# A change to a kernel

A Trainium2 kernel in raw Bass. Each change is traced through the code before it is run; then its result is given, and at the end why.

## The inputs

From the reference program:

~~~python
D_MODEL = 1024
BATCH = 1
SEQ = 256
DEPTH = 2
N_A_LAYERS = DEPTH // 2
N_B_LAYERS = DEPTH - N_A_LAYERS
D_FF = 2816
CONV_WIDTH = 3
N_HEADS = 16
N_KV_GROUPS = 4
HEADS_PER_GROUP = N_HEADS // N_KV_GROUPS
HEAD_DIM = D_MODEL // N_HEADS
N_BRANCH = 3
CMP_BLOCK = 32
CMP_STRIDE = 16
CMP_HIDDEN = 2 * HEAD_DIM
SLC_BLOCK = 64
N_SELECT = 16
WINDOW = 512
Q_BLOCK = 128
N_BUCKETS = 32
MAX_EXACT = N_BUCKETS // 2
MAX_DISTANCE = 4096
EPS = 1e-6
NEG = -1e30
BIG = 1e30
QBLK = 128
NORM_EPS = 1e-6
ROPE_BASE = 10000.0
MAX_POS_OFFSET = 4096
A_HEADS = 8
A_HEAD_DIM = 64
IDX_HEADS = 4
IDX_DIM = 64
DSA_TOPK = 256
A_WIDTH = A_HEADS * A_HEAD_DIM
B_HEADS = 4
B_QK_DIM = 64
B_V_DIM = 128
RET_CHUNK = 128
B_WIDTH = B_HEADS * B_V_DIM
C_HEADS = 4
C_QK_DIM = 64
C_V_DIM = 128
C_WIDTH = C_HEADS * C_V_DIM
D_HEADS = 8
D_NOPE_DIM = 64
D_ROPE_DIM = 32
D_V_DIM = 64
D_Q_LORA = 256
D_KV_LORA = 128
D_WIDTH = D_HEADS * D_V_DIM
EVEN_MIX_WIDTH = A_WIDTH + B_WIDTH
EVEN_IN = sum(EVEN_WIDTHS)
def setup_inputs(seed=0):
    out = dict(first_inputs(seed))
    for name, value in second_inputs(seed + 1).items():
        if name != "x":
            out[name + "_2"] = value
    return out
def setup_inputs(seed=0):
    import zlib
    import numpy as np
    out = dict(_drawn_inputs(seed))
    spreads = {}
    factors = {'ffn2_norm': 3.116,
     'attn_q_norm': 7.746,
     'kv_norm': 5.181,
     'k_norm': 7.448,
     'cmp_pe_k': 4.583,
     'post_norm_2': 3.446,
     'diff_subln_2': 6.727,
     'mla_q_norm_2': 8.0,
     'mla_kv_norm_2': 8.0}
    for name, (base, spread) in spreads.items():
        noise = np.random.default_rng([zlib.crc32(name.encode()), seed]).standard_normal(out[name].shape)
        drawn = base * np.exp(spread * noise) if base else spread * noise
        out[name] = __import__('jax').numpy.asarray(drawn.astype(out[name].dtype))
    for name, factor in factors.items():
        out[name] = (out[name] * factor).astype(out[name].dtype)
    return out
~~~

## The kernel

This version passes the check below. Parts that the changes do not touch are left out, as marked.

~~~python
from contextlib import ExitStack
import numpy as np
import concourse.bass as bass
from concourse import mybir
F32 = mybir.dt.float32
F32R = mybir.dt.float32r
BF16 = mybir.dt.bfloat16
I32 = mybir.dt.int32
ALU = mybir.AluOpType
ACT = mybir.ActivationFunctionType
AX = mybir.AxisListType.X
P = 128
T = 256
D = 1024
KT = D // P
FF = 2816
FC = FF // P
# ... lines 18 to 24 left out
NC = 15
LAM_INIT = 0.8 - 0.6 * float(np.exp(-0.3))
SQRT_D = 0.125
PI_A, PI_B = 6.28125, 1.93500518798828125e-3
# ... lines 29 to 35 stand in the diff
BW = 383
G_FFN1_0, G_FFN1_1, G_MIX_0, G_MIX_1, G_FFN2_0, G_FFN2_1, G_PRE_0, G_PRE_1, G_POST_0, G_POST_1, G_KV = range(11)
def shape_constants():
    c = np.zeros((P, C_W), np.float32)
    i = np.arange(P)
    c[:, C_ID:C_ID + P] = np.eye(P)
    c[:, C_BLK:C_BLK + P] = (i[:, None] // 64 == i[None, :] // 64)
    c[:, C_ONE:C_ONE + P] = 1.0
    for m in range(P):
        lo = m % 64 < 32
        c[m + 32 if lo else m - 32, C_PB + m] = -1.0 if lo else 1.0
    for m in range(64, 96):
        lo = m < 80
        c[m + 16 if lo else m - 16, C_PD + m] = -1.0 if lo else 1.0
    k = np.arange(T)
    c[:, C_M:C_M + T] = np.where(k[None, :] <= P + i[:, None], 0.0, NEG)
    c[:, C_M + T:C_M + 384] = np.where(i[None, :] <= i[:, None], 0.0, NEG)
    for h in range(4):
# ... lines 54 to 56 left out
        c[:, C_DEC + 384 * h:C_DEC + 384 * h + T] = dec
        c[:, C_DEC + 384 * h + T:C_DEC + 384 * (h + 1)] = dec[:, :P]
# ... lines 59 to 74 left out
def build(nc, a, out):
    ctx = ExitStack()
    with ctx:
# ... lines 78 to 80 left out
        def S(name):
            if name not in sems:
                sems[name] = ctx.enter_context(nc.semaphore(name))
            return sems[name]
# ... lines 85 to 90 left out
        cst = sb("cst", [P, C_W])
# ... lines 92 to 94 left out
        onehot = sb("onehot", [33, 2 * EW])
        rb = sb("rb", [33, 16])
        vecs = arena[:, 11].rearrange("p (a b) -> p a b", a=2)
        par = sb("par", [P, 160])
# ... lines 99 to 107 left out
        posi = arena[:, 10].bitcast(I32)
        angles, turn = (arena[:, 8], arena[:, 12]), arena[:, 9]
        rope = sb("rope", [P, 4, T])
        eps = sb("eps", [P, 1])
        lut = sb("lut", [P, 1])
# ... lines 113 to 120 left out
        rln = sb("rln", [P, T])
# ... lines 122 to 132 left out
        bank = [ctx.enter_context(nc.psum_tensor(f"bank{i}", [P, 512], F32)) for i in range(8)]
# ... lines 134 to 148 left out
        frow = t384[:, :, :, :].rearrange("p a b c -> p (a b c)")
# ... lines 150 to 170 left out
        MIX = {"nsa": [qT[:, i] for i in range(8)],
# ... lines 172 to 175 left out
        w1s = (pbuf[:, :, :].rearrange("p a c -> p (a c)")[:, 0:16 * P].rearrange("p (j c) -> p j c", c=P),
# ... lines 177 to 240 left out
        PARAMS = []
        row = 0
        for w, n in (("ffn1_norm", 16), ("mix_norm", 16), ("ffn2_norm", 16), ("pre_norm_2", 16), ("post_norm_2", 16)):
            PARAMS.append((vecs[row:row + n, 0, :], a[w].rearrange("a (t p) -> (a t) p", p=P)))
            row += n
        PARAMS.append((vecs[80:88, 0, :], a["kv_norm"].rearrange("(t p) -> t p", p=P)))
        PARAMS.append((vecs[88:112, 0, :], a["conv_w"][0].rearrange("w (t p) -> (w t) p", p=P)))
        PARAMS.append((vecs[112:113, 0, :], a["diff_subln_2"]))
        PARAMS.append((vecs[113:115, 0, :], a["mla_q_norm_2"][0].rearrange("(t p) -> t p", p=P)))
        PARAMS.append((vecs[115:116, 0, :], a["mla_kv_norm_2"]))
        for half in range(2):
            c = slice(64 * half, 64 * half + 64)
            PARAMS.append((vecs[116:117, 0, c], a["attn_q_norm"]))
            PARAMS.append((vecs[117:120, 0, c], a["k_norm"]))
            PARAMS.append((w2k[:, c], a["cmp_w2_k"]))
# ... lines 256 to 262 stand in the diff
            wa, wb = Ring("a"), Ring("b")
            def load_in(f, i, u):
                wa.wait_free(sp, i, u)
                s = wa.slot(u)
                for g in range(2):
                    sp.dma_start(raw_a[:, s, :, g * P:(g + 1) * P], ffn_in[f][:, :, g, bass.ds(i * T + u * P, P)]
                                 ).then_inc(wa.loaded[s], 16)
# ... lines 270 to 285 stand in the diff
                wb.advance(FC)
            def load_conv():
                def load(i, u):
                    load_groups(i, u, 0, (0, 1))
                    sp.wait_ge(S("b_lo"), wb.n + u + 1 + 2 * i)
                    s = wb.slot(u)
                    sp.dma_start(raw_b[:, s], conv_out[:, bass.ds(i * 2 + u, 1), :].rearrange("p a c -> p (a c)")
                                 ).then_inc(wb.loaded[s], 16)
                    load_groups(i, u, 1, (2,))
                def load_groups(i, u, j, groups):
                    wa.wait_free(sp, 2 * i, 2 * u + j)
                    s = wa.slot(j)
                    for k, g in enumerate(groups):
                        sp.dma_start(raw_a[:, s, :, k * P:(k + 1) * P],
                                     conv_in[:, :, g, bass.ds(i * T + u * P, P)]).then_inc(wa.loaded[s], 16)
                chunks(sp, KT, load)
# ... lines 302 to 306 left out
            def load_a(dst, src):
                wa.wait_free(sp)
                s = wa.slot()
                sp.dma_start(dst(s), src).then_inc(wa.loaded[s], 16)
                wa.advance()
            def load_rows(w):
                v = kmaj(w)
                for c in range(KT):
                    sp.wait_ge(S("b_lo"), wb.n + 1)
                    s = wb.slot()
                    sp.dma_start(raw_b[:, s], v[:, c, :]).then_inc(wb.loaded[s], 16)
                    wb.advance()
            for tt in range(2):
                sp.dma_start(xn[:, tt, :], a["x"][0, tt * P:(tt + 1) * P, :]).then_inc(S("x_loaded"), 16)
# ... lines 321 to 330 stand in the diff
            load_cols(q_w, Q_COLS)
            load_ffn_first(3)
            load_rows(a["attn_w_o"][0])
            load_ffn(3)
            load_cols(even_w, EVEN_COLS)
            sp.wait_ge(S("rot_ready"), 1)
            sp.dma_start(uq, kmaj(a["mla_w_uq_2"][0])).then_inc(S("latent_w_loaded"), 16)
            sp.dma_start(ukv, a["mla_w_ukv_2"][0]).then_inc(S("latent_w_loaded"), 16)
# ... lines 339 to 341 left out
            for j in range(4):
                half, tt = j // 2, j % 2
                c = slice(half * 512, (half + 1) * 512)
                sp.wait_ge(S("y_copied"), j + 1)
                sp.dma_start(out[0, tt * P:(tt + 1) * P, c], xn[:, tt, c]).then_inc(S("y_stored"), 16)
            sp.wait_ge(S("y_stored"), 64)
            sp.wait_ge(S("bias_stored"), 128)
        def fm(chunk, dst, func=ACT.Copy):
            return (chunk, [("F", 0, lambda w: w[:, 0:P], P), ("F", T, lambda w: w[:, P:T], P)],
                    lambda act, b: act.activation(dst.rearrange("p t c -> p (t c)"), b[:, :], func))
        def nat(chunk, col, n, dst, func=ACT.Copy):
            return (chunk, [("N", T * tt, lambda w: w[:, col:col + n], tt) for tt in range(2)],
                    lambda act, b: act.activation(dst, b[:, :].rearrange("p (t c) -> p t c", t=2)[:, :, 0:n], func))
# ... lines 355 to 385 left out
        def nsa_units():
            units = []
            for pair in range(8):
                maps = []
                for h in (2 * pair, 2 * pair + 1):
# ... lines 391 to 397 left out
                    for br in range(2):
                        src = kT if (g % 2) * 64 == half else kS
# ... lines 400 to 446 left out
        def _(pe):
            wb = Ring("b")
            n = dict(rn=0, sq=0, sqn=0, pj=0, ffn=0, hid=0, sa=0, ps=0, res=4)
            mm = nc.tensor.matmul
            pe.sem_inc(wb.free, 2)
            def sum_squares(nacc, w, mat, src=None):
                src = sqs[:, :] if src is None else src
                n["sq"] += 1
                pe.wait_ge(S("sq_ready"), n["sq"])
                pe.wait_ge(S("rt_ready"), n["rn"])
# ... lines 457 to 461 left out
            def sum_residual():
                pe.wait_ge(S("rt_ready"), n["rn"])
# ... lines 464 to 473 left out
            def sum_pairs():
                n["ps"] += 2
                pe.wait_ge(S("pairs_ready"), n["ps"])
                pe.wait_ge(S("rt_ready"), n["rn"])
# ... lines 478 to 485 left out
            def mm3(dst, wh, wl, xh, xl, start, stop):
                mm(dst, wh, xh, start=start, stop=False)
                mm(dst, wh, xl, start=False, stop=False)
                return mm(dst, wl, xh, start=False, stop=stop)
            def open_bank(b):
                mm(bank[b][:, :], zero[:, 0:P], zero[:, :], start=True, stop=False)
            def close_bank(b):
                return mm(bank[b][:, :], zero[:, 0:P], zero[:, :], start=False, stop=True)
            def open_acc():
                for b in range(4):
                    mm(bank[b][:, :], zero[:, 0:P], zero[:, :], start=True, stop=False)
            def add_rows(i, u, xh, xl, chunks):
# ... lines 498 to 500 left out
                for o in range(KT):
                    c = slice(o * P, (o + 1) * P)
                    m = mm3(acc(o), wbh[:, s, c], wbl[:, s, c], xh, xl, False, False)
                    if o == KT - 1:
                        m.then_inc(wb.free, 1)
# ... lines 506 to 512 stand in the diff
                    pe.wait_ge(S("gs_ready"), n["ffn"] + u + 1 + 2 * i)
                    s, at = (n["sa"] + u) % 2, 4 + (n["ffn"] + u) % 2
                    b = bank[at]
                    if i is FIRST and u == 0:
                        for k in range(KT):
                            wait_hn(k)
                            if k == 0:
                                open_bank(at)
                            for g in range(2):
                                c = slice(g * P, (g + 1) * P)
                                mm3(b[:, g * T:(g + 1) * T], wah[:, s, k, c], wal[:, s, k, c],
                                    hnh[:, k, :], hnl[:, k, :], False, False)
                        close_bank(at).then_inc(S("gu_ready"), 1)
                        return
                    for g in range(2):
                        c = slice(g * P, (g + 1) * P)
                        for k in range(KT):
                            m = mm3(b[:, g * T:(g + 1) * T], wah[:, s, k, c], wal[:, s, k, c],
                                    hnh[:, k, :], hnl[:, k, :], k == 0, k == KT - 1)
                    m.then_inc(S("gu_ready"), 1)
                def down(i, u):
                    pe.wait_ge(S("hid_ready"), n["ffn"] + u + 3 + 2 * i)
                    hs = (n["hid"] + u) % 2
                    add_rows(i, u, hidh[:, hs, :], hidl[:, hs, :], FC)
# ... lines 537 to 542 stand in the diff
                n["res"] += 4
                for k in ("ffn", "hid", "sa"):
                    n[k] += FC
                wb.advance(FC)
            def conv():
                n["hn"] += 4
                def gates_in(i, u):
# ... lines 550 to 561 left out
                                    hnh[:, k, :], hnl[:, k, :], False, False)
                        close_bank(b).then_inc(S("bc_ready"), 1)
# ... lines 564 to 569 stand in the diff
                        for k in range(KT):
                            m = mm3(dst, wah[:, s, k, c], wal[:, s, k, c], hnh[:, k, :], hnl[:, k, :],
# ... lines 572 to 574 left out
                    m.then_inc(S("v_ready"), 1)
# ... lines 576 to 588 left out
            def project(name, between=lambda chunk: None):
                jobs = JOBS[name]
                for idx, (chunk, parts, _) in enumerate(jobs):
# ... lines 592 to 618 left out
            def attend(name, between=lambda st: None):
                maps = flat(name)
                M, m0_, u0_ = len(maps), MBASE[name], UBASE[name]
                for st in range(M + LAG + 1):
# ... lines 623 to 654 left out
                    if st >= LAG + 1:
# ... lines 656 to 665 left out
                        if m["kind"] == "full":
                            mm(o[row:row + dv, 0:T], m["v"][0], pt[:, 0:T], start=first, stop=False)
                            x = mm(o[row:row + dv, P:T], m["v"][1], pt[:, T:384], start=False, stop=last)
# ... lines 669 to 676 stand in the diff
                    for tt in range(2):
# ... lines 678 to 691 stand in the diff
            def kv_between(c):
                if c == 2:
                    for i in range(2):
                        for b in range(NC):
                            at = EW + 224 + P * i - 16 * b
                            x = mm(bank[1][:, (i * NC + b) * 16:(i * NC + b + 1) * 16], onehot[:, at:at + P], rb[:, :],
# ... lines 698 to 702 left out
            pe.wait_ge(S("cmp_w_loaded"), 32)
            for v in range(2):
                pe.wait_ge(S("blk_ready"), 8 * (v + 1))
                if v == 1:
                    pe.wait_ge(S("rt_ready"), n["rn"])
                for j in range(16):
                    x = mm(bank[7 - v][:, 0:60], w1s[v][:, j, :], blk[:, v, j, :], start=j == 0, stop=j == 15)
                x.then_inc(S("cmp_ready"), 1)
            ffn(sums=False)
# ... lines 712 to 740 left out
            def retention_scores(heads):
                for h in heads:
# ... lines 743 to 748 left out
                    mm(b[:, T:384], k[:, P:T], q[:, P:T], start=True, stop=True).then_inc(S("ret_s"), 1)
# ... lines 750 to 759 left out
            def even_between(c):
# ... lines 761 to 774 left out
                elif c == 7:
                    pe.wait_ge(S("pj_evac"), PJ["q"] + 7)
                    pe.wait_ge(S("rt_ready"), n["rn"])
# ... lines 778 to 796 left out
            def odd_between(c):
# ... lines 798 to 814 left out
                elif c == 6:
                    pe.wait_ge(S("rt_ready"), n["rn"])
# ... lines 817 to 829 left out
                elif c == 9:
                    for j in range(4):
                        pe.wait_ge(S("k96_evac"), j + 1)
                        mm(bank[j][0:96, :], cst[0:96, C_PD:C_PD + 96], q96[0:96, 2 * j:2 * j + 2, :],
# ... lines 834 to 850 left out
        def _(act):
            link = Link(act, "act_link")
# ... lines 853 to 862 stand in the diff
                act.activation(wah[:, s, :, 0:w], raw_a[:, wa.slot(u), :, 0:w], ACT.Copy).then_inc(S("a_hi"), 1)
            def hi_b(i=0, u=0):
# ... lines 865 to 867 left out
                act.activation(wbh[:, s], raw_b[:, s], ACT.Copy).then_inc(S("b_hi"), 1)
            def hi_first(kind, u):
                if kind == "ffn":
                    hi_a(2, T, 0, u)
                elif kind == "conv":
                    conv_hi(0, 0, u)
                else:
                    hi_a(1, COLS[kind][u][1], 0, u)
            def first_two(kind):
                for u in range(2):
                    hi_first(kind, u)
            def conv_hi(i, u, j):
                s, parts = wa.slot(j), 2 - j
                act.wait_ge(wa.loaded[s], wa.base[s] + 16 * parts * (u + 1) + 32 * parts * i)
                act.activation(wah[:, (n["sa"] + j) % 2, :, 0:parts * P], raw_a[:, s, :, 0:parts * P], ACT.Copy
                               ).then_inc(S("a_hi"), 1)
            def squares(srcs):
                dst = sqs[:, :]
                at = 0
                act.wait_ge(S("ss_ready"), n["rn"])
# ... lines 888 to 891 left out
            def take_root(w, inv):
                act.wait_ge(S("ss_ready"), n["rn"] + 1)
                act.wait_ge(S("rt_used"), n["rn"])
                act.activation(rt[:, 0:w], bank[6][:, 0:w], ACT.Sqrt, bias=eps[:, 0:1], scale=inv
                               ).then_inc(S("rt_ready"), 1)
# ... lines 897 to 901 left out
            def root_residual(src, wait):
                link(act.activation(lut[:, :], eps[:, :], ACT.Sqrt))
                act.wait_ge(S("ss_ready"), n["rn"])
# ... lines 905 to 908 left out
                act.wait_ge(S("ss_ready"), n["rn"] + 1)
                act.wait_ge(S("rt_used"), n["rn"])
                act.activation(rt[:, 0:T], bank[6][:, 0:T], ACT.Sqrt, bias=eps[:, 0:1], scale=1.0 / D
                               ).then_inc(S("rt_ready"), 1)
                n["rn"] += 1
# ... lines 914 to 918 left out
            def gained(g, j):
                for t in (2 * j, 2 * j + 1):
                    x = act.activation(hnh[:, t, :], hres[:, t, :], ACT.Copy, scale=gains[:, g, t:t + 1])
# ... lines 922 to 926 left out
            def deferred_norm(g):
                act.wait_ge(S("ss_ready"), n["rn"])
                for j in range(4):
                    act.wait_ge(S("res_ready"), 4 * n["res"] + 1 + j)
                    gained(g, j)
# ... lines 932 to 940 stand in the diff
                               ).then_inc(S("rt_ready"), 1)
                n["rn"] += 1
            def split_norm():
                act.wait_ge(S("pj_ready"), n["pj"])
                for j in range(4):
                    n["nf"] += 1
                    act.wait_ge(S("nf_ready"), n["nf"])
                    act.activation(hnh[:, 2 * j:2 * j + 2, :], sqm[:, 2 * j:2 * j + 2, :], ACT.Copy
                                   ).then_inc(S("hnh_ready"), 1)
            def ffn(after, sums=True, tasks={}):
                hi_b()
                def step(i, u, more_a=True, more_b=True, last=None):
                    gs = (n["ffn"] + u) % 2
                    act.wait_ge(S("gs_ready"), n["ffn"] + u + 3 + 2 * i)
                    act.activation(silu[:, gs, :], tmp[:, gs, 0:T], ACT.Silu).then_inc(S("silu_ready"), 1)
                    if more_a:
                        hi_a(2, T, i, u + 2)
                    if last is not None:
                        hi_first(after, last)
                    if more_b:
                        hi_b(i, u + 1)
                if sums:
                    act.wait_ge(S("gu_ready"), n["ffn"] + 1)
                    hi_a(2, T, 0, 2)
                    root_pairs()
                    link(act.activation(lut[:, :], eps[:, :], ACT.Silu))
                head = 2 + max(tasks, default=0) // 2 * 2
                for c in range(head):
                    step(c // 2, c % 2, more_a=c > 0 or not sums)
                    if c in tasks:
                        tasks[c]()
                with act.Fori(head // 2, FC // 2 - 1) as i:
                    for u in range(2):
                        step(i, u)
                n["sa"] += FC
                wa.advance(FC, 2)
                step(FC // 2 - 1, 0, False, True, 0)
                step(FC // 2 - 1, 1, False, False, 1)
                n["ffn"] += FC
                wb.advance(FC)
            def conv(after):
                hi_b()
                def step(i, u):
                    act.wait_ge(S("bc_ready"), u + 1 + 2 * i)
                    conv_hi(i, u + 1, 0)
                    act.wait_ge(S("v_ready"), u + 1 + 2 * i)
                    conv_hi(i, u + 1, 1)
                    hi_b(i, u + 1)
                act.wait_ge(S("bc_ready"), 1)
                conv_hi(0, 1, 0)
                act.wait_ge(S("v_ready"), 1)
# ... lines 992 to 994 left out
                step(0, 1)
                with act.Fori(1, KT // 2 - 1) as i:
                    for u in range(2):
                        step(i, u)
                step(KT // 2 - 1, 0)
                n["sa"] += 2 * KT
                conv_advance(wa)
# ... lines 1002 to 1009 stand in the diff
                    act.wait_ge(S("pj_ready"), n["pj"] + 1)
                    evac(act, bank[4 + n["pj"] % 2]).then_inc(S("pj_evac"), 1)
# ... lines 1012 to 1025 left out
            def attend(name, between=lambda st: None):
                maps = flat(name)
                M, m0_ = len(maps), MBASE[name]
                for st in range(M + LAG):
                    between(st)
                    if st >= LAG:
# ... lines 1032 to 1036 left out
                        if maps[st - LAG][0]["kind"] == "full":
                            x = act.activation(ptb[:, g % 2, :], b[:, 0:384], ACT.Copy)
                        else:
                            x = act.activation(ptb[0:NC, g % 2, 0:T], b[0:NC, 0:T], ACT.Copy)
                        x.then_inc(S("pt_copied"), 1)
                    if st < M:
# ... lines 1043 to 1045 left out
                        cuts = ((0, T, 1), (T, 384, 0)) if maps[st][0]["kind"] == "full" else \
                            ((0, NC, 0), (NC, 2 * NC, 1))
                        for lo, hi, i in cuts:
                            x = act.activation(pbuf[:, r, lo:hi], pbuf[:, r, lo:hi], ACT.Exp,
# ... lines 1050 to 1068 stand in the diff
                return [(x[:, 2 * j:2 * j + 2, :].rearrange("p t c -> p (t c)"), 512)]
            def kv_between(c):
                if c == 3:
                    act.wait_ge(S("bias_ready"), 1)
                    act.activation(tcmp[:, 0:480], bank[1][:, 0:480], ACT.Copy).then_inc(S("tcmp_copied"), 1)
# ... lines 1074 to 1079 left out
            first_two("ffn")
# ... lines 1081 to 1086 left out
            ffn("q", sums=False)
# ... lines 1088 to 1107 left out
            def even_between(c):
# ... lines 1109 to 1115 left out
                elif c in (7, 9):
                    for h in ((0, 1) if c == 7 else (2, 3)):
                        act.wait_ge(S("ret_o"), h + 1)
                        act.activation(bqk[:, h, :], bank[6 + h % 2][:, 0:T], ACT.Copy).then_inc(S("ret_out"), 1)
# ... lines 1120 to 1133 left out
            def odd_between(c):
# ... lines 1135 to 1142 left out
                elif c == 5:
                    for j in range(4):
                        act.wait_ge(S("q96_mm"), j + 1)
                        act.activation(q96[0:96, 2 * j:2 * j + 2, :].rearrange("p t c -> p (t c)"),
                                       bank[j][0:96, :], ACT.Copy).then_inc(S("q96_evac"), 1)
                elif c == 6:
                    act.wait_ge(S("mv_mm"), 1)
                    for tt in range(2):
                        act.activation(mv[:, tt, :], bank[6 + tt][:, :], ACT.Copy).then_inc(S("mv_evac"), 1)
                elif c == 7:
                    for j in range(4):
                        act.wait_ge(S("k96_mm"), j + 1)
                        act.activation(k96[0:64, 2 * j:2 * j + 2, :].rearrange("p t c -> p (t c)"),
                                       bank[j][0:64, :], ACT.Copy).then_inc(S("k96_evac"), 1)
# ... lines 1157 to 1171 left out
        def _(v):
            link = Link(v, "dve_link")
            n = dict(rn=0, ffn=0, hid=0, acc=0, sa=0, ra=0, gh=0, sqn=0)
            v.sem_inc(S("a_free"), 2)
            v.sem_inc(S("hid_ready"), 2)
            v.sem_inc(S("gs_ready"), 2)
            v.sem_inc(S("conv_ready"), 2)
            def inverse_root(w, dst=rstd):
                v.wait_ge(S("rt_ready"), n["rn"] + 1)
                link(v.reciprocal(dst[:, 0:w], rt[:, 0:w]))
                v.sem_inc(S("rt_used"), 1)
                n["rn"] += 1
# ... lines 1184 to 1193 left out
            def lo_a(w=T, i=0, u=0):
# ... lines 1195 to 1199 left out
                v.sem_inc(S("a_free"), 1)
            def lo_first(kind, u):
                lo_a(T if kind == "ffn" else (T, P)[u] if kind == "conv" else COLS[kind][u][1], 0, u)
            def first_two(kind):
                for u in range(2):
                    lo_first(kind, u)
# ... lines 1206 to 1255 left out
            def ffn(after, sums=True, tasks={}):
                if sums:
                    inverse_root(T, rln)
                def step(i, u, more=True):
                    hs, gs = (n["hid"] + u) % 2, (n["ffn"] + u) % 2
                    v.wait_ge(S("gu_ready"), n["ffn"] + u + 1 + 2 * i)
                    v.tensor_tensor(tmp[:, gs, :].rearrange("p (g c) -> p g c", g=2),
                                    bank[4 + gs][:, :].rearrange("p (g c) -> p g c", g=2),
                                    rln[:, None, :].to_broadcast([P, 2, T]), ALU.mult).then_inc(S("gs_ready"), 1)
                    v.wait_ge(S("silu_ready"), n["ffn"] + u + 1 + 2 * i)
                    link(v.tensor_tensor(hf[:, hs, :], silu[:, gs, :], tmp[:, gs, T:2 * T], ALU.mult))
                    v.wait_ge(wb_free, WB["n"] + u + 1 + 2 * i)
                    split(hidh[:, hs, :], hidl[:, hs, :], hf[:, hs, :]).then_inc(S("hid_ready"), 1)
                    if more:
                        lo_a(T, i, u + 2)
                head = max(tasks, default=-1) // 2 * 2 + 2
                for c in range(head):
                    step(c // 2, c % 2)
                    if c in tasks:
                        tasks[c]()
                base = link.n - 2 * head
                with v.Fori(head // 2, FC // 2 - 1) as i:
                    for u in range(2):
                        link.n = i * 4 + (base + 2 * u)
                        step(i, u)
                link.n = base + 2 * (FC - 2)
                advance_a(FC)
                step(FC // 2 - 1, 0, False)
                lo_first(after, 0)
                step(FC // 2 - 1, 1, False)
                n["ffn"] += FC
                n["hid"] += FC
                WB["n"] += FC
# ... lines 1289 to 1309 stand in the diff
                    for w in (1, 0):
                        link(v.scalar_tensor_tensor(y, ub[:, w:w + T], convw[:, w, bass.ds(c, 1)], y,
                                                    ALU.mult, ALU.add))
                    link(v.tensor_tensor(hf[:, hs, :], bank[b][:, 0:T], y, ALU.mult))
# ... lines 1314 to 1321 stand in the diff
                    v.wait_ge(S("a_hi"), at)
                    v.tensor_tensor(wal[:, s, :, 0:w], raw_a[:, (n["ra"] + j) % 2, :, 0:w],
# ... lines 1324 to 1331 stand in the diff
                link.n = base + 8 * (KT - 2)
                step(KT // 2 - 1, 0)
                advance_a(2 * KT)
                step(KT // 2 - 1, 1, False)
                n["hid"] += KT
                WB["n"] += KT
            def attend(name, between=lambda st: None):
                maps = flat(name)
                M, m0_, u0_ = len(maps), MBASE[name], UBASE[name]
                for st in range(M + LAG + 2):
# ... lines 1342 to 1363 left out
                    if 1 <= st <= M:
# ... lines 1365 to 1373 left out
                        lo, hi = (T, 384) if m["kind"] == "full" else (0, NC)
                        v.wait_ge(S("rs_ready"), g + 1)
                        v.tensor_scalar(pbuf[:, r, lo:hi], pbuf[:, r, lo:hi], rs[:, r, 0:1], None, ALU.mult
                                        ).then_inc(S("p0_scaled"), 1)
                    if st >= LAG + 2 and maps[st - LAG - 2][4]:
                        g, ui = m0_ + st - LAG - 2, maps[st - LAG - 2][1]
                        _, tile, gate = STAGES[name][ui]
                        dst = MIX[name][tile]
                        v.wait_ge(S("pv_done"), g + 1)
                        src = bank[4 + (u0_ + ui) % 2][:, 0:T]
                        if gate is None:
                            x = v.tensor_copy(dst, src)
                        else:
                            x = v.tensor_tensor(dst, src, gate, ALU.mult)
                        x.then_inc(S("o_evac"), 1)
                        if name != "odd" or tile >= 4:
                            v.wait_ge(S("o_evac"), u0_ + ui + 1)
                            last = split(hnh[:, tile, :], hnl[:, tile, :], dst)
                return last
            def mix_rest():
                for c in range(2, KT):
                    v.wait_ge(S("b_hi"), WB["n"] + c + 1)
                    v.tensor_tensor(wbl[:, c % 2], raw_b[:, c % 2], wbh[:, c % 2].bitcast(F32), ALU.subtract
                                    ).then_inc(S("b_lo"), 1)
# ... lines 1398 to 1417 stand in the diff
                link(v.tensor_scalar(turn[:, :], ang, 1.0 / (2 * np.pi), MAGIC, ALU.mult, ALU.add))
                link(v.tensor_scalar(turn[:, :], turn[:, :], -MAGIC, None, ALU.add))
                for part in (PI_A, PI_B, PI_C):
                    link(v.scalar_tensor_tensor(ang, turn[:, :], -part, ang, ALU.mult, ALU.add))
                link(v.tensor_scalar(ang, ang, float(np.float32(3.14159)), float(np.float32(-3.14159)),
                                     ALU.min, ALU.max))
                v.sem_inc(S("ang_ready"), 1)
            def cosines(i):
                v.wait_ge(S("sin_ready"), i + 1)
# ... lines 1427 to 1435 stand in the diff
            residual(1.0, G_FFN2_0)
            lo_first("ffn", 1)
            ffn("kv")
            residual(0.5)
            lo_first("kv", 1)
            norm(G_KV)
            v.tensor_copy(rln[:, :], rstd[:, 0:T])
            def kv_between(c):
                if c in (3, 5):
                    r = (c - 3) // 2
                    inverse_root(512)
# ... lines 1447 to 1449 left out
            v.sem_inc(S("kT_ready"), 1)
            for j in range(4):
                gained_lo(G_FFN1_1, j)
            first_two("ffn")
            ffn("q", sums=False)
            residual(0.5)
            lo_first("q", 1)
# ... lines 1457 to 1472 left out
            v.sem_inc(S("nsa_in"), 1)
# ... lines 1474 to 1487 left out
            def index_sums(heads):
                for h in heads:
# ... lines 1490 to 1497 left out
                    v.sem_inc(S("score_done"), 1)
# ... lines 1499 to 1504 left out
            def group_norm(j):
                inverse_root(512)
                r2 = bqk[:, 2 * j:2 * j + 2, :].rearrange("p t c -> p (t c)")
# ... lines 1508 to 1510 left out
            SPANS = {1: (0, T), 0: (T, P)}
            def best(tt, rounds):
                lo, w = SPANS[tt]
# ... lines 1514 to 1524 left out
            def even_between(c):
# ... lines 1526 to 1530 left out
                elif c == 3:
                    rotate(2)
                    rotate(3)
                    v.sem_inc(S("rot_ready"), 1)
# ... lines 1535 to 1547 left out
                elif c == 10:
                    v.wait_ge(S("gn_sum"), 1)
                    for j in range(2):
                        r2 = bqk[:, 2 * j:2 * j + 2, :].rearrange("p t c -> p (t c)")
                        link(v.scalar_tensor_tensor(r2, bank[2 + j][:, :], -1.0 / P, r2, ALU.mult, ALU.add))
                        v.sem_inc(S("gn_centered"), 1)
# ... lines 1554 to 1568 left out
            v.sem_inc(S("dsa_in"), 1)
# ... lines 1570 to 1582 left out
            def odd_between(c):
                if c == 0:
# ... lines 1585 to 1588 left out
                    v.sem_inc(S("lam_in"), 1)
# ... lines 1590 to 1599 left out
                elif c == 4:
                    v.wait_ge(S("dkr_swap"), 1)
                    link(v.tensor_tensor(tmp[r, 0, 0:T], bank[7][r, 0:T], rope[r, 3, :], ALU.mult))
                    v.sem_inc(S("dkr_turned"), 1)
# ... lines 1604 to 1617 left out
            v.sem_inc(S("odd_in"), 1)
            def c_norm(st):
                if st in (C_DONE - 3, C_DONE + 1):
                    v.wait_ge(S("o_evac"), UBASE["odd"] + (2 if st < C_DONE else 4))
                    v.sem_inc(S("c_out"), 1)
# ... lines 1623 to 1640 left out
        def _(g):
            g.sem_inc(S("b_lo"), 2)
            n = dict(hn=0, b=0, sa=0)
            def after_first_a(name):
                g.wait_ge(S("a_lo"), n["sa"] + 2)
                n["sa"] += {"ffn": FC, "conv": 2 * KT}[name]
# ... lines 1647 to 1661 left out
            g.memset(rb[32:33, :], 1.0).then_inc(S("rb_one"), 1)
            g.dma_start(onehot[:, :], a["onehot"]).then_inc(S("onehot_loaded"), 16)
            g.dma_start(rb[0:32, :], a["rel_bias"]).then_inc(S("onehot_loaded"), 16)
# ... lines 1665 to 1673 stand in the diff
                                frow[0:16, None, 0:BW].to_broadcast([16, 16, BW])).then_inc(S("bias_stored"), 16)
            n["b"] += FC
            after_first_a("conv")
            rows(KT)
            after_first_a("ffn")
            rows(FC)
            norm()
            n["sa"] += len(KV_COLS)
            g.wait_ge(S("pj_evac"), 2)
# ... lines 1683 to 1689 stand in the diff
                        src = raw if gr % 2 == b else raws
                        r = slice(64 * b, 64 * b + 64)
                        t = src[r, 2 * w + gr // 2]
# ... lines 1693 to 1699 left out
            def diagonals(u):
                for lo, w, off in ((0, T, 127), (T, P, 127 + P)):
                    g.dma_start(t384[:, u % 2, :, lo:lo + w],
# ... lines 1703 to 1709 left out
            def attend(name):
                for st, (m, ui, *_) in enumerate(flat(name)):
# ... lines 1712 to 1716 left out
                    lo, hi = (0, T) if m["kind"] == "full" else (NC, 2 * NC)
# ... lines 1718 to 1740 left out
def kernel(**inputs):
# ... lines 1742 to 1744 left out
    consts, onehot = shape_constants()
# ... lines 1746 to 1754 left out
~~~

## The check

Each version is built for the chip and then run in the instruction-level simulator with its race detector on. The run must end, and the outputs must be finite and agree with the reference within bounds. A version can fail by a data race, a semaphore race, a deadlock, NaN or inf, wrong values, a read of memory that it has not written, or a refusal by the build. The simulator fills memory that was never written with NaN and refuses most reads of bytes that still belong to an earlier tile.

## Change 1, to the kernel above

~~~diff
--- before.py
+++ after.py
@@ -29,7 +29,7 @@
 PI_C = 2 * np.pi - PI_A - PI_B
 MAGIC = 12582912.0
 FIRST = 0
-C_ID, C_BLK, C_PB, C_PD, C_ONE, C_M, C_DEC, C_FRB, C_FRD, C_PM = (
+C_ID, C_ONE, C_BLK, C_PB, C_PD, C_M, C_DEC, C_FRB, C_FRD, C_PM = (
     0, 128, 256, 384, 512, 640, 1024, 1024 + 4 * 384, 1025 + 4 * 384, 1026 + 4 * 384)
 C_W = C_PM + 1
 EW = 511
@@ -256,7 +256,7 @@
         for i, w in enumerate(("cmp_pe_k", "cmp_pe_v")):
             PARAMS.append((vecs[16 * i:16 * i + 16, 1, :], a[w].rearrange("(j b) d -> j (b d)", b=2)))
         PARAMS.append((w2v[:, :], a["cmp_w2_v"]))
-        NPAR = len(PARAMS)
+        NPAR, NGAIN = len(PARAMS), 6
         block = ctx.enter_context(nc.Block())
         @block.sync
         def _(sp):
@@ -270,16 +270,20 @@
             def load_ffn_first(f):
                 for u in range(2):
                     load_in(f, 0, u)
-            def load_ffn(f):
+            def load_ffn(f, extra={}):
                 def load_out(i, u):
                     sp.wait_ge(S("b_lo"), wb.n + u + 1 + 2 * i)
                     s = wb.slot(u)
                     sp.dma_start(raw_b[:, s], ffn_out[f][:, bass.ds(i * 2 + u, 1), :].rearrange("p a c -> p (a c)")
                                  ).then_inc(wb.loaded[s], 16)
-                with sp.Fori(0, FC // 2 - 1) as i:
-                    for u in range(2):
-                        load_out(i, u)
-                        load_in(f, i, u + 2)
+                cuts = [0] + sorted(extra) + [FC // 2 - 1]
+                for lo, hi in zip(cuts, cuts[1:]):
+                    if lo in extra:
+                        extra[lo]()
+                    with sp.Fori(lo, hi) as i:
+                        for u in range(2):
+                            load_out(i, u)
+                            load_in(f, i, u + 2)
                 for u in range(2):
                     load_out(FC // 2 - 1, u)
                 wa.advance(FC, 2)
@@ -321,10 +325,11 @@
             load_ffn_first(0)
             load_ffn(0)
             load_conv()
-            for v, w in enumerate(("cmp_w1_k", "cmp_w1_v")):
-                sp.dma_start(w1s[v], a[w].rearrange("(j p) c -> p j c", p=P)).then_inc(S("cmp_w_loaded"), 16)
+            def load_cmp(v):
+                sp.dma_start(w1s[v], a[("cmp_w1_k", "cmp_w1_v")[v]].rearrange("(j p) c -> p j c", p=P)
+                             ).then_inc(S("cmp_w_loaded"), 16)
             load_ffn_first(1)
-            load_ffn(1)
+            load_ffn(1, {3: lambda: load_cmp(0), 6: lambda: load_cmp(1)})
             load_cols(kv_w, KV_COLS)
             load_ffn_first(2)
             load_ffn(2)
@@ -506,7 +511,7 @@
                     if last and o % 2:
                         mm(bank[o // 2][:, :], zero[:, 0:P], zero[:, :], start=False, stop=True
                            ).then_inc(S("acc_ready"), 1)
-            def ffn(sums=True):
+            def ffn(sums=True, extra=lambda: None):
                 n["hn"] += 4
                 def up(i, u):
                     pe.wait_ge(S("a_lo"), n["sa"] + u + 1 + 2 * i)
@@ -537,6 +542,7 @@
                 def after_first():
                     if sums:
                         sum_pairs()
+                    extra()
                     pe.wait_ge(S("res_ready"), n["res"])
                     open_acc()
                 staged(pe, FC, up, down, after_first)
@@ -564,6 +570,8 @@
                     for g, dst in enumerate((bank[b][:, 0:T], bank[b][:, T:2 * T], bank[b + 1][:, 0:T])):
                         if i is FIRST and u == 0 and g < 2:
                             continue
+                        if g == 2 and u == 1:
+                            pe.wait_ge(S("rt_ready"), n["rn"])
                         if g != 1:
                             pe.wait_ge(S("a_lo"), n["sa"] + 2 * u + g // 2 + 1 + 4 * i)
                         s, c = (n["sa"] + g // 2) % 2, slice(g % 2 * P, g % 2 * P + P)
@@ -669,8 +677,13 @@
                         else:
                             x = mm(o[row:row + dv, 0:T], m["v"], pt[0:NC, 0:T], start=first, stop=last)
                         x.then_inc(S("pv_done"), 1)
+            pe.wait_ge(S("const_loaded"), 16)
+            pe.wait_ge(S("gains_loaded"), 16 * NGAIN)
+            pe.transpose(bank[6][:, 0:88], vecs[0:88, 0, :], cst[0:88, C_ID:C_ID + 88]).then_inc(S("par_turned"), 1)
+            pe.wait_ge(S("onehot_loaded"), 32)
+            pe.wait_ge(S("rb_one"), 1)
+            mm(bank[7][0:16, 0:EW], rb[:, :], onehot[:, 0:EW], start=True, stop=True).then_inc(S("rows_ready"), 1)
             pe.wait_ge(S("x_loaded"), 32)
-            pe.wait_ge(S("const_loaded"), 16)
             pe.wait_ge(S("zero_ready"), 1)
             for j in range(4):
                 for t in range(2):
@@ -678,14 +691,13 @@
                         x = pe.transpose(bank[j][:, t * T + tt * P:t * T + (tt + 1) * P],
                                          xn[:, tt, (2 * j + t) * P:(2 * j + t + 1) * P], ident)
                 x.then_inc(S("xt_ready"), 1)
-            pe.wait_ge(S("params_loaded"), 16 * NPAR)
-            pe.transpose(bank[7][:, 0:120], vecs[0:120, 0, :], cst[0:120, C_ID:C_ID + 120])
-            pe.transpose(bank[7][:, 128:160], vecs[0:32, 1, :], cst[0:32, C_ID:C_ID + 32]
-                         ).then_inc(S("par_turned"), 1)
-            pe.wait_ge(S("onehot_loaded"), 32)
-            pe.wait_ge(S("rb_one"), 1)
-            mm(bank[6][0:16, 0:EW], rb[:, :], onehot[:, 0:EW], start=True, stop=True).then_inc(S("rows_ready"), 1)
-            ffn()
+            def rest_of_parameters():
+                pe.wait_ge(S("params_loaded"), 16 * (NPAR - NGAIN))
+                pe.transpose(bank[6][:, 0:120], vecs[0:120, 0, :], cst[0:120, C_ID:C_ID + 120])
+                pe.transpose(bank[6][:, 128:160], vecs[0:32, 1, :], cst[0:32, C_ID:C_ID + 32]
+                             ).then_inc(S("par_turned"), 1)
+            pe.wait_ge(S("bias_copied"), 1)
+            ffn(extra=rest_of_parameters)
             conv()
             ffn()
             norm()
@@ -853,10 +865,9 @@
             n = dict(rn=0, pj=0, ffn=0, acc=0)
             wa, wb = Ring("a"), Ring("b")
             n["sa"] = 0
-            act.dma_start(cst[:, :], a["consts"]).then_inc(S("const_loaded"), 16)
-            act.dma_start(posi[:, :], a["positions_2"].to_broadcast([P, T])).then_inc(S("pos_loaded"), 16)
-            for dst, src in PARAMS:
-                act.dma_start(dst, src).then_inc(S("params_loaded"), 16)
+            act.dma_start(cst[:, 0:C_BLK], a["consts"][:, 0:C_BLK]).then_inc(S("const_loaded"), 16)
+            for dst, src in PARAMS[:NGAIN]:
+                act.dma_start(dst, src).then_inc(S("gains_loaded"), 16)
             def hi_a(parts=1, w=T, i=0, u=0):
                 wa.wait_loaded(act, i, u, parts)
                 s = (n["sa"] + u) % 2
@@ -932,9 +943,11 @@
                     if j:
                         square_residual(j - 1)
                 square_residual(3)
+                load_root()
                 n["res"] += 1
+            def load_root():
+                link(act.activation(lut[:, :], eps[:, :], ACT.Sqrt))
             def root_pairs():
-                link(act.activation(lut[:, :], eps[:, :], ACT.Sqrt))
                 act.wait_ge(S("ss_ready"), n["rn"] + 1)
                 act.wait_ge(S("rt_used"), n["rn"])
                 act.activation(rt[:, 0:T], bank[7][:, T:2 * T], ACT.Sqrt, bias=eps[:, 0:1], scale=1.0 / D
@@ -1002,8 +1015,6 @@
                 wb.advance(KT)
                 act.wait_ge(S("bc_ready"), KT)
                 hi_first(after, 0)
-                act.wait_ge(S("v_ready"), KT)
-                hi_first(after, 1)
             def project(name, between=lambda chunk: None):
                 jobs = JOBS[name]
                 for idx, (chunk, _, evac) in enumerate(jobs):
@@ -1050,19 +1061,25 @@
                                                bias=nmx[:, r, i:i + 1], accum_out=sm[:, r, i:i + 1])
                         x.then_inc(S("exp_ready"), 1)
             act.wait_ge(S("eps_ready"), 1)
-            first_two("ffn")
+            load_root()
+            act.wait_ge(S("rows_ready"), 1)
+            act.activation(frow[0:16, 0:EW], bank[7][0:16, 0:EW], ACT.Copy).then_inc(S("bias_copied"), 1)
             act.wait_ge(S("par_ready"), 1)
             deferred_norm(G_FFN1_0)
-            act.wait_ge(S("rows_ready"), 1)
-            act.activation(frow[0:16, 0:EW], bank[6][0:16, 0:EW], ACT.Copy).then_inc(S("bias_copied"), 1)
+            first_two("ffn")
+            for dst, src in PARAMS[NGAIN:]:
+                act.dma_start(dst, src).then_inc(S("params_loaded"), 16)
+            act.dma_start(cst[:, C_BLK:C_W], a["consts"][:, C_BLK:C_W]).then_inc(S("rest_loaded"), 16)
+            act.dma_start(posi[:, :], a["positions_2"].to_broadcast([P, T])).then_inc(S("rest_loaded"), 16)
             def sines(i):
                 act.wait_ge(S("ang_ready"), i + 1)
                 act.activation(rope[:, 2 * i, :], angles[i], ACT.Sin, scale=0.5)
                 act.activation(rope[:, 2 * i + 1, :], angles[i], ACT.Sin).then_inc(S("sin_ready"), 1)
-            ffn("conv", tasks={2: lambda: sines(0), 3: lambda: sines(1)})
+            ffn("conv", tasks={4: lambda: sines(0), 5: lambda: sines(1)})
             deferred_norm(G_MIX_0)
             conv("ffn")
             deferred_norm(G_FFN2_0)
+            hi_first("ffn", 1)
             ffn("kv")
             norm()
             def pair(x, j):
@@ -1289,21 +1306,17 @@
             wb_free = S("b_free")
             WB = dict(n=0)
             def conv(after):
-                inverse_root(T, rln)
                 r2 = rstd[:, 0:T]
                 link(v.memset(tmp[:, 0, 0:2], 0.0))
-                link(v.tensor_tensor(r2, rln[:, :], rln[:, :], ALU.mult))
-                def step(i, u, more=True):
+                def step(i, u, more=True, ahead=True):
                     c = 2 * i + u
                     hs = (n["hid"] + u) % 2
                     b = 4 + 2 * u
                     ub, y = tmp[:, 0, 0:T + 2], tmp[:, 1, 0:T]
                     v.wait_ge(S("bc_ready"), u + 1 + 2 * i)
                     link(v.tensor_tensor(silu[:, u, :], bank[b][:, T:2 * T], r2, ALU.mult))
-                    if more:
+                    if more and ahead:
                         lo_conv(i, u + 1, 0)
-                    else:
-                        lo_first(after, 0)
                     v.wait_ge(S("v_ready"), u + 1 + 2 * i)
                     link(v.tensor_tensor(ub[:, 2:T + 2], silu[:, u, :], bank[b + 1][:, 0:T], ALU.mult))
                     link(v.tensor_scalar(y, ub[:, 2:T + 2], convw[:, 2, bass.ds(c, 1)], None, ALU.mult))
@@ -1314,8 +1327,10 @@
                     link(v.tensor_tensor(hf[:, hs, :], hf[:, hs, :], rln[:, :], ALU.mult))
                     v.wait_ge(wb_free, WB["n"] + u + 1 + 2 * i)
                     split(hidh[:, hs, :], hidl[:, hs, :], hf[:, hs, :]).then_inc(S("conv_ready"), 1)
-                    if more:
+                    if more and ahead:
                         lo_conv(i, u + 1, 1)
+                    if not more:
+                        lo_first(after, 0)
                 def lo_conv(i, u, j):
                     at = n["sa"] + 2 * u + j + 1 + 4 * i
                     s, w = (n["sa"] + j) % 2, (2 - j) * P
@@ -1324,8 +1339,14 @@
                                     wah[:, s, :, 0:w].bitcast(F32), ALU.subtract).then_inc(S("a_lo"), 1)
                     v.wait_ge(S("a_lo"), at)
                     v.sem_inc(S("a_free"), 1)
+                for j in range(2):
+                    lo_conv(0, 1, j)
+                inverse_root(T, rln)
+                link(v.tensor_tensor(r2, rln[:, :], rln[:, :], ALU.mult))
                 base = link.n
-                with v.Fori(0, KT // 2 - 1) as i:
+                step(0, 0, ahead=False)
+                step(0, 1)
+                with v.Fori(1, KT // 2 - 1) as i:
                     for u in range(2):
                         link.n = i * 16 + (base + 8 * u)
                         step(i, u)
@@ -1398,20 +1419,23 @@
                 WB["n"] += KT
             v.memset(eps[:, :], EPS).then_inc(S("eps_ready"), 1)
             v.memset(zero[:, :], 0.0).then_inc(S("zero_ready"), 1)
+            v.wait_ge(S("par_turned"), 1)
+            v.tensor_copy(par[:, 0:88], bank[6][:, 0:88]).then_inc(S("par_ready"), 1)
             for j in range(4):
                 v.wait_ge(S("xt_ready"), j + 1)
                 v.tensor_copy(hres[:, 2 * j:2 * j + 2, :].rearrange("p t c -> p (t c)"), bank[j][:, :]
                               ).then_inc(S("res_ready"), 1)
-            v.wait_ge(S("const_loaded"), 16)
-            v.wait_ge(S("par_turned"), 1)
-            v.tensor_copy(par[:, 0:120], bank[7][:, 0:120])
-            link(v.tensor_copy(par[:, 128:160], bank[7][:, 128:160]))
-            v.sem_inc(S("par_ready"), 1)
-            lo_first("ffn", 0)
+            v.wait_ge(S("par_ready"), 1)
             for j in range(4):
                 gained_lo(G_FFN1_0, j)
+            lo_first("ffn", 0)
             add_pairs()
             lo_first("ffn", 1)
+            def copy_parameters():
+                v.wait_ge(S("par_turned"), 2)
+                v.tensor_copy(par[:, 88:120], bank[6][:, 88:120])
+                link(v.tensor_copy(par[:, 128:160], bank[6][:, 128:160]))
+                v.sem_inc(S("par_ready"), 1)
             def reduce_angle(ang, col):
                 link(v.tensor_copy(ang, posi[:, :]))
                 link(v.tensor_scalar(ang, ang, cst[:, col:col + 1], None, ALU.mult))
@@ -1427,9 +1451,11 @@
                 c = rope[:, 2 * i, :]
                 link(v.tensor_tensor(c, c, c, ALU.mult))
                 link(v.tensor_scalar(c, c, -2.0, 1.0, ALU.mult, ALU.add))
-            v.wait_ge(S("pos_loaded"), 16)
-            ffn("conv", tasks={1: lambda: reduce_angle(angles[0], C_FRB), 2: lambda: reduce_angle(angles[1], C_FRD),
-                               4: lambda: cosines(0), 5: lambda: cosines(1)})
+            def first_angle():
+                v.wait_ge(S("rest_loaded"), 32)
+                reduce_angle(angles[0], C_FRB)
+            ffn("conv", tasks={1: copy_parameters, 3: first_angle, 4: lambda: reduce_angle(angles[1], C_FRD),
+                               6: lambda: cosines(0), 7: lambda: cosines(1)})
             residual(0.5, G_MIX_0)
             lo_first("conv", 1)
             conv("ffn")
@@ -1665,9 +1691,10 @@
             g.wait_ge(S("rb_one"), 1)
             g.dma_start(lamp[:, :, :], a["diff_lambda_2"].to_broadcast([P, 4, 64])).then_inc(S("lamp_loaded"), 16)
             after_first_a("ffn")
-            g.wait_ge(S("bias_copied"), 1)
             for c in range(FC):
                 lo_b(c // 2, c % 2)
+                if c == 1:
+                    g.wait_ge(S("bias_copied"), 1)
                 if c % 2 and c < 16:
                     q = slice(8 * (c - 1), 8 * (c + 1))
                     g.dma_start(fscr[q].rearrange("q h m -> h q m"),
@@ -1683,7 +1710,7 @@
             for d in range(2):
                 g.dma_start(raws[64 * d:64 * d + 64], raw[64 - 64 * d:128 - 64 * d]).then_inc(S("swap_raw"), 16)
             g.wait_ge(S("swap_raw"), 32)
-            g.wait_ge(S("par_ready"), 1)
+            g.wait_ge(S("par_ready"), 2)
             for w in range(2):
                 for gr in range(4):
                     for b in range(2):
~~~

### Trace

**Step 1. Hunks in order.**
- Constants: C_ONE moves to 128, C_BLK to 256, C_PB to 384, C_PD to 512. C_M stays at 640.
- NGAIN = 6 is added.
- SP `load_ffn` splits its loop at `extra`. The two cmp_w1 loads move into ffn 1 at i = 3 and 6.
- PE `ffn` gains `extra`, run in `after_first`. PE conv gains a wait on `rt_ready` before the bank 7 write.
- PE start: gains turn into bank 6 and bias rows go to bank 7. The rest of the parameters turn into bank 6 later.
- ACT start: `cst` arrives in two DMAs, with new `gains_loaded` and `rest_loaded`. `load_root` is split from `root_pairs`, `first_two` follows the norm, and the sines move to 4 and 5.
- ACT conv drops `hi_first(after, 1)`, which reappears after `deferred_norm(G_FFN2_0)`.
- DVE conv: `lo_conv(0, 1, j)` runs before `inverse_root`, steps 0 and 1 are peeled, and `lo_first(after, 0)` moves to the end of the last step.
- DVE start: `par` is filled in two parts, and the tasks move to 1, 3, 4, 6, 7.
- GpSimd: `bias_copied` is awaited at c == 1, and `par_ready` is awaited at 2.

**Step 2. Does every reader of `cst` have its columns?** The early DMA brings columns 0 to 255: identity and ones. The start-up transposes use identity only. `shape_constants` fills by name in 128-column blocks at 0, 128, 256, 384 and 512, so none overlap. Columns 256 to 2562 come with `rest_loaded`. DVE waits for 32, the sum of exactly two DMAs, before reading C_FRB. Later readers on PE sit behind DVE's `hid_ready` and `gs_ready` of chunks after 3, so they inherit that wait.

**Step 3. Parameter rows.** Five norms of 16 rows plus 8 for `kv_norm` make 88 rows in six DMAs, which matches `16 * NGAIN`. Eleven gains of 8 columns fill `par[:, 0:88]`. The first transpose is [88, 128] into bank 6 with an 88-wide identity. The second reads rows 0 to 119, and the list covers 88–111, 112, 113–114, 115, 116 and 117–119. All are written, and its wait of `16 * (NPAR - NGAIN)` equals the DMAs ACT issues.

**Step 4. Bank 6 reuse.** Could the second transpose overwrite bank 6 while DVE reads it? DVE's copy increments `par_ready`. ACT waits for it before the gained values, and PE's first `up` calls `wait_hn(k)` before reaching `after_first`. The copy is therefore complete. DVE's second copy waits `par_turned` 2. The next printed user of bank 6 is conv at u = 1, behind the residual that follows this ffn on DVE.

**Step 5. Bank 7 at the start.** PE writes `bank[7][0:16, 0:EW]`, 511 columns, within one bank. ACT copies it and increments `bias_copied`. PE waits for that before `ffn`, so `sum_pairs`, whose result ACT reads at `bank[7][:, T:2 * T]`, comes after. GpSimd's first read of `frow` is at c == 1, after its new wait in the same iteration. Later DMAs on that engine follow it.

**Step 6. Start-up cycle?** PE needs the gains, onehot and x, none dependent on ACT's later work. ACT issues the gain DMAs first, then waits `rows_ready`, then `par_ready` 1. DVE waits `par_turned` 1, copies, then copies `hres`. ACT's `deferred_norm` needs `res_ready` only. DVE's `gained_lo` precedes `lo_first`, and ACT's norm precedes `first_two`: the same order on both sides. PE's `after_first` waits `params_loaded`, whose DMAs ACT issues before entering `ffn`. No cycle.

**Step 7. Tasks in ffn 0.** DVE at c = 1 waits `par_turned` 2; PE gives it in `after_first`, before any `down`. `first_angle` at c = 3 precedes ACT's sines(0) at c = 4. DVE's second angle follows its step 4 and needs nothing from ACT; ACT's step 5 waits for DVE's step 5, which comes afterwards. Cosines at 6 and 7 wait `sin_ready` 1 and 2, given after ACT steps 4 and 5. Heads are 8 on DVE and 6 on ACT, both even. DVE's base is `link.n - 2 * head`, so at i = 4 the loop starts at the real count whatever links the tasks added.

**Step 8. DVE conv order.** For `lo_conv(0, 1, 0)`, `at` = sa + 3. ACT's matching `conv_hi` follows `bc_ready` 1, so PE has finished that `wal` slot. For j = 1, `at` = sa + 4, after `v_ready` 1. PE's first gates need only a_lo sa + 1 and sa + 2, already given. `inverse_root` next waits for ACT's root; its conv call is in lines left out, but nothing printed makes it depend on later DVE work. Step (0,0) skips the look-ahead and step (0,1) makes (0,2), so no chunk is doubled or lost.

**Step 9. Link count in conv.** The step shows seven links, and `split` must add one: ffn counts two per step with one link printed. That makes eight. Two peeled steps give base + 16, and i = 1, u = 0 sets exactly that. After i = 2, u = 1 the count is base + 48 = base + 8 * (KT - 2).

**Step 10. Bank 7 in conv.** Formerly a_lo sa + 3 came after `inverse_root`, which held PE back from bank 7 while ACT read the root sums. That cover has gone. For u = 1, `bank[b + 1]` is bank 7, and PE now waits `rt_ready` at `n["rn"]` there. If `sum_pairs` precedes this chunk, ACT's read is covered. If it follows instead, DVE reads v of chunk 1 only after `inverse_root`, hence after the sum and root, and `conv_ready` holds back the next reuse. Either placement closes. The ordering of `staged` itself is left out.

**Step 11. End of conv.** `hi_first("ffn", 0)` follows `bc_ready` KT. `hi_first("ffn", 1)` now follows `deferred_norm`, whose `res_ready` waits stand behind all of conv's products, so the slot-1 weights are free. DVE's second low part stands after `residual`, which needs no `a_hi`. GpSimd's wait for a_lo sa + 2 comes after its conv rows, so it cannot starve conv.

**Step 12. SP loop and tables.** Cuts are 0, 3, 6, 10, so i runs 0–2, 3–5, 6–9 with absolute indices; with no extra it is 0–9. The cmp loads are issued later than before and still precede PE's wait for 32. Removing the Sqrt load from `root_pairs` changes table timing only, because `take_root`-style activations name Sqrt themselves and `lut` is scratch. `vecs` and `posi` stay live longer in arena slots 11 and 10. Printed writers in that span are slots 8, 9 and 12 only; other arena users are left out.

**Step 13. Weighing.** No fault follows from the printed lines. The riskiest access is PE's early write of bank 7 in conv against ACT's root read, closed by `if g == 2 and u == 1: pe.wait_ge(S("rt_ready"), n["rn"])`. Next is the reuse of bank 6, closed by the `par_ready` to `wait_hn` chain. The remaining doubt is an unseen alias of arena slots or an unseen wait. The forecast is that the version passes.

Verdict before the run: it passes the check (chance of passing: 83 in 100).

### Result

The version passed the check. It also gave the right result on a Trainium2 chip.

## Why change 1 passed

A near version failed with a data race:

~~~text
PsumBankConflict: PSUM bank conflict (core 0): Activation READ(bank7) and the earlier PE WRITE(bank7) both use PSUM bank 7, partitions 0-31, and nothing orders them: the earlier instruction is PE instruction #72 and engine Activation is only synchronized with PE instructions through #71.
Prior Instruction I-729 :  PE Matmult wait:S[params_loaded]>=208 out=[dt.float32@bank7_set:[[512, 128], [1, 120]]] in=[dt.float32@cst_set:[[2563, 120], [1, 120]], dt.float32@arena_set+2816:[[11264, 120], [1, 128]]] start_tensor_calc=True stop_tensor_calc=True is_transpose=True tile_size=(128, 128) tile_position=(0, 0) 
[cut]
~~~

From that version to this one (the hunks that bear on the fault; one other is left out):

~~~diff
--- before.py
+++ after.py
@@ -679,4 +681,7 @@
             pe.wait_ge(S("gains_loaded"), 16 * NGAIN)
             pe.transpose(bank[6][:, 0:88], vecs[0:88, 0, :], cst[0:88, C_ID:C_ID + 88]).then_inc(S("par_turned"), 1)
+            pe.wait_ge(S("onehot_loaded"), 32)
+            pe.wait_ge(S("rb_one"), 1)
+            mm(bank[7][0:16, 0:EW], rb[:, :], onehot[:, 0:EW], start=True, stop=True).then_inc(S("rows_ready"), 1)
             pe.wait_ge(S("x_loaded"), 32)
             pe.wait_ge(S("zero_ready"), 1)
@@ -689,11 +694,8 @@
             def rest_of_parameters():
                 pe.wait_ge(S("params_loaded"), 16 * (NPAR - NGAIN))
-                pe.transpose(bank[7][:, 0:120], vecs[0:120, 0, :], cst[0:120, C_ID:C_ID + 120])
-                pe.transpose(bank[7][:, 128:160], vecs[0:32, 1, :], cst[0:32, C_ID:C_ID + 32]
+                pe.transpose(bank[6][:, 0:120], vecs[0:120, 0, :], cst[0:120, C_ID:C_ID + 120])
+                pe.transpose(bank[6][:, 128:160], vecs[0:32, 1, :], cst[0:32, C_ID:C_ID + 32]
                              ).then_inc(S("par_turned"), 1)
-                pe.wait_ge(S("onehot_loaded"), 32)
-                pe.wait_ge(S("rb_one"), 1)
-                mm(bank[6][0:16, 0:EW], rb[:, :], onehot[:, 0:EW], start=True, stop=True
-                   ).then_inc(S("rows_ready"), 1)
+            pe.wait_ge(S("bias_copied"), 1)
             ffn(extra=rest_of_parameters)
             conv()
@@ -1061,4 +1063,6 @@
             act.wait_ge(S("eps_ready"), 1)
             load_root()
+            act.wait_ge(S("rows_ready"), 1)
+            act.activation(frow[0:16, 0:EW], bank[7][0:16, 0:EW], ACT.Copy).then_inc(S("bias_copied"), 1)
             act.wait_ge(S("par_ready"), 1)
             deferred_norm(G_FFN1_0)
@@ -1068,12 +1072,9 @@
             act.dma_start(cst[:, C_BLK:C_W], a["consts"][:, C_BLK:C_W]).then_inc(S("rest_loaded"), 16)
             act.dma_start(posi[:, :], a["positions_2"].to_broadcast([P, T])).then_inc(S("rest_loaded"), 16)
-            def bias_rows_out():
-                act.wait_ge(S("rows_ready"), 1)
-                act.activation(frow[0:16, 0:EW], bank[6][0:16, 0:EW], ACT.Copy).then_inc(S("bias_copied"), 1)
             def sines(i):
                 act.wait_ge(S("ang_ready"), i + 1)
                 act.activation(rope[:, 2 * i, :], angles[i], ACT.Sin, scale=0.5)
                 act.activation(rope[:, 2 * i + 1, :], angles[i], ACT.Sin).then_inc(S("sin_ready"), 1)
-            ffn("conv", tasks={1: bias_rows_out, 4: lambda: sines(0), 5: lambda: sines(1)})
+            ffn("conv", tasks={4: lambda: sines(0), 5: lambda: sines(1)})
             deferred_norm(G_MIX_0)
             conv("ffn")
@@ -1433,6 +1434,6 @@
             def copy_parameters():
                 v.wait_ge(S("par_turned"), 2)
-                v.tensor_copy(par[:, 88:120], bank[7][:, 88:120])
-                link(v.tensor_copy(par[:, 128:160], bank[7][:, 128:160]))
+                v.tensor_copy(par[:, 88:120], bank[6][:, 88:120])
+                link(v.tensor_copy(par[:, 128:160], bank[6][:, 128:160]))
                 v.sem_inc(S("par_ready"), 1)
             def reduce_angle(ang, col):
~~~

The tightest place is `after_first` in the first ffn. PE runs `sum_pairs()` and then `extra()`, whose transposes wait only for `params_loaded`. ACT's `root_pairs` reads `bank[7][:, T:2 * T]` after `ss_ready`, and nothing printed makes PE wait for that read before the transposes. They are safe because they write another bank: `pe.transpose(bank[6][:, 0:120], ...)`.

In the near version they wrote `bank[7]`. The message names the PE transpose with `params_loaded` >= 208, which is 16 * (19 - 6), and says ACT is synchronized with PE only through #71, while the transpose is #72. The ACT read is likely `root_pairs`. Disjoint columns do not help: the PSUM page and the message both count the bank and partitions, not the address.

Bank 6 had to be free for this. The bias rows therefore moved to bank 7 before ffn, and `pe.wait_ge(S("bias_copied"), 1)` holds PE until ACT has copied them. DVE's earlier copy out of bank 6 is ordered by `par_ready`, then ACT's `deferred_norm`, then PE's `wait_hn`.

The trace in hindsight. The forecast was right. Steps 4 and 5 carry most of it: the bank 6 reuse and the `bias_copied` wait before `ffn`. 

The trace still missed the sharpest question: it never set the new transposes behind `sum_pairs` against ACT's root read of bank 7, so it never said why they may not write bank 7 without a wait for that read. It ranked the conv guard of step 10 first instead; a version lacking only that guard is not run.

Step 10 rests on the left-out placement of the sum, step 9 on an unseen link in `split`, step 11 on an unseen `residual`, and step 12 on unseen arena users. The pass settles these doubts for this version in the simulator.

To carry over. When a PE write is moved to stand right after a matmul whose result another engine reads, check that it targets a different PSUM bank or a different 32-partition quadrant, or waits for that read; different columns of the same bank and quadrant are not enough.
